# A change to a kernel

A Trainium2 kernel in Tile. Each change is traced through the code before it is run; then its result is given, and at the end why.

## The inputs

From the reference program:

~~~python
D_MODEL = 1024
BATCH = 1
SEQ = 512
DEPTH = 1
PLE_DIM = 256
RET_HEADS = 4
RET_QK_DIM = 256
RET_V_DIM = 512
RET_CHUNK = 128
MLA_HEADS = 8
MLA_NOPE_DIM = 128
MLA_ROPE_DIM = 64
MLA_QK_DIM = MLA_NOPE_DIM + MLA_ROPE_DIM
MLA_V_DIM = 128
MLA_Q_LORA = 384
MLA_KV_LORA = 256
ATTN_BLOCK = 128
D_FF = 4 * D_MODEL
ROPE_BASE = 10000.0
RMS_EPS = 1e-6
RET_QK_W = RET_HEADS * RET_QK_DIM
RET_V_W = RET_HEADS * RET_V_DIM
MLA_V_W = MLA_HEADS * MLA_V_DIM
IN_SIZES = (RET_QK_W, RET_QK_W, RET_V_W, RET_V_W, MLA_Q_LORA, MLA_KV_LORA, MLA_ROPE_DIM, D_MODEL, D_MODEL)
IN_WIDTH = sum(IN_SIZES)
kernel_name = "hybrid_retention_mla_gated_block"
_drawn_inputs = setup_inputs
def setup_inputs(seed: int = 0) -> dict:
    key = jax.random.key(seed)
    ks = jax.random.split(key, 24)
    def dense(k, shape, fan_in):
        return jax.random.normal(k, shape, jnp.float32) * (fan_in ** -0.5)
    def gain(k, n):
        return 1.0 + 0.05 * jax.random.normal(k, (DEPTH, n), jnp.float32)
    x = jax.random.normal(ks[0], (BATCH, SEQ, D_MODEL), jnp.float32)
    p = jax.random.normal(ks[1], (DEPTH, BATCH, SEQ, PLE_DIM), jnp.float32)
    offset = jax.random.randint(ks[2], (BATCH, 1), 0, 1024, dtype=jnp.int32)
    positions = offset + jnp.arange(SEQ, dtype=jnp.int32)[None, :]
    return {
        "x": x,
        "p": p,
        "positions": positions,
        "norm_mix": gain(ks[3], D_MODEL),
        "w_in": dense(ks[4], (DEPTH, D_MODEL, IN_WIDTH), D_MODEL),
        "ret_norm": gain(ks[5], RET_V_W),
        "q_lat_norm": gain(ks[6], MLA_Q_LORA),
        "kv_lat_norm": gain(ks[7], MLA_KV_LORA),
        "w_uq": dense(ks[8], (DEPTH, MLA_Q_LORA, MLA_HEADS * MLA_QK_DIM), MLA_Q_LORA),
        "w_ukv": dense(ks[9], (DEPTH, MLA_KV_LORA, MLA_HEADS * (MLA_NOPE_DIM + MLA_V_DIM)), MLA_KV_LORA),
        "q_norm": gain(ks[10], MLA_QK_DIM),
        "k_norm": gain(ks[11], MLA_QK_DIM),
        "w_br": dense(ks[12], (DEPTH, RET_V_W, D_MODEL), RET_V_W),
        "w_bm": dense(ks[13], (DEPTH, MLA_V_W, D_MODEL), MLA_V_W),
        "w_o": dense(ks[14], (DEPTH, D_MODEL, D_MODEL), D_MODEL),
        "norm_mlp": gain(ks[15], D_MODEL),
        "w_up": dense(ks[16], (DEPTH, D_MODEL, D_FF), D_MODEL),
        "w_down": dense(ks[17], (DEPTH, D_FF, D_MODEL), D_FF),
        "norm_ple": gain(ks[18], D_MODEL),
        "w_ple_gate": dense(ks[19], (DEPTH, D_MODEL, D_MODEL), D_MODEL),
        "w_ple": dense(ks[20], (DEPTH, PLE_DIM, D_MODEL), PLE_DIM),
    }
def setup_inputs(seed=0):
    import zlib
    import numpy as np
    out = dict(_drawn_inputs(seed))
    spreads = {}
    factors = {'ret_norm': 14.997,
     'q_lat_norm': 8.0,
     'kv_lat_norm': 8.0,
     'q_norm': 8.0,
     'k_norm': 8.0,
     'norm_ple': 61.116,
     'norm_mlp': 3.755}
    for name, (base, spread) in spreads.items():
        noise = np.random.default_rng([zlib.crc32(name.encode()), seed]).standard_normal(out[name].shape)
        drawn = base * np.exp(spread * noise) if base else spread * noise
        out[name] = __import__('jax').numpy.asarray(drawn.astype(out[name].dtype))
    for name, factor in factors.items():
        out[name] = (out[name] * factor).astype(out[name].dtype)
    return out
~~~

## The kernel

This version passes the check below. Parts that the changes do not touch are left out, as marked.

~~~python
from contextlib import ExitStack
import numpy as np
import concourse.bass as bass
import concourse.tile as tile
from concourse import mybir
from concourse._compat import with_exitstack
F32 = mybir.dt.float32
F32R = mybir.dt.float32r
I32 = mybir.dt.int32
AF = mybir.ActivationFunctionType
ALU = mybir.AluOpType
AX = mybir.AxisListType
P = 128
S = 512
D = 1024
RH, RQK, RV = 4, 256, 512
MH, NOPE, ROPE, VD = 8, 128, 64, 128
QL, KVL = 384, 256
QKD = NOPE + ROPE
DFF = 4096
EPS = 1e-6
O_RQ, O_RK, O_RV, O_RG, O_CQ, O_CKV, O_KR, O_GR, O_GM = 0, 1024, 2048, 4096, 6144, 6528, 6784, 6848, 7872
G_MIX, G_RET, G_QL, G_KVL, G_QN, G_QA, G_QB, G_KN, G_KR, G_MLP, G_PLE, G_N = (
    0, 8, 24, 27, 29, 30, 31, 32, 33, 34, 42, 50)
C_ID, C_MASK, C_IND, C_INVR, C_INVM, C_SGN, C_N = 0, 128, 256, 260, 261, 262, 263
NDYN, NKEEP, NW, NRAW, NDRAW, AHEAD, PREP, EARLY, PAD = 45, 16, 3, 6, 4, 1, 3, 1, 104
GROUPS = DFF // 1024
def _tiles(w, rows, cols):
    m = w[rows][:, cols]
    nk = m.shape[0] // P
    return m.reshape(nk, P, m.shape[1]).transpose(1, 0, 2).reshape(P, nk * m.shape[1])
def _rng(a, n):
    return np.arange(a, a + n)
def chunk_specs():
    spec = {}
    def add(key, name, rows, cols):
        spec[key] = (len(rows) // P * len(cols), lambda w: _tiles(w[name], rows, cols))
# ... lines 38 to 61 left out
        for key, name in (("bm", "w_bm"), ("o", "w_o"), ("pg", "w_ple_gate")):
            add((key, n), name, full, _rng(n * P, P))
    for h in range(RH):
        for key, o in (("rq", O_RQ), ("rk", O_RK)):
# ... lines 66 to 73 left out
    for kb in range(2):
        for fb in range(2):
            for q in range(RH // 2):
                for c in range(2):
                    add(("w", ("rv", q), kb, fb, c), "w_in", _rng(kb * S + c * 2 * P, 2 * P), _rng(O_RV + (2 * q + fb) * RV, RV))
            for h in range(RH):
                add(("w", ("rg", h), kb, fb, 0), "w_in", _rng(kb * S, S), _rng(O_RG + h * RV + fb * 256, 256))
    for gg in range(GROUPS):
# ... lines 82 to 90 left out
def constants():
# ... lines 92 to 97 left out
    c[:, C_INVM] = np.tile(10000.0 ** (-np.arange(32, dtype=np.float64) / 32), 4)
    c[64:96, C_SGN] = -1.0
    c[96:128, C_SGN] = 1.0
    log_g = np.log1p(-np.exp2(-5.0 - np.arange(RH)))
    diff = (np.arange(640) - 128)[None, :] - np.arange(P)[:, None]
    dec = np.where(diff >= 0, np.exp(np.maximum(diff, 0)[None] * log_g[:, None, None]), 0.0) * RQK ** -0.5
    return c, dec.astype(np.float32)
@with_exitstack
def trunk_layer(ctx: ExitStack, tc: tile.TileContext, xT, pT, pos, gains, const, decay, wstream, outT):
    nc = tc.nc
    cpool = ctx.enter_context(tc.tile_pool(name="cpool", bufs=1))
    small = ctx.enter_context(tc.tile_pool(name="small", bufs=3))
    small.tile([P, PAD], F32, tag="pad", name="pad", bufs=1)
    wpool = ctx.enter_context(tc.tile_pool(name="wpool", bufs=NW))
    keep = ctx.enter_context(tc.tile_pool(name="keep", bufs=NKEEP))
    spill = ctx.enter_context(tc.tile_pool(name="spill", bufs=1, space=bass.MemoryType.DRAM))
    head = ctx.enter_context(ExitStack())
    hpool = head.enter_context(tc.tile_pool(name="hpool", bufs=1))
    dyn = head.enter_context(tc.tile_pool(name="dyn", bufs=NDYN))
    psum = head.enter_context(tc.tile_pool(name="psum", bufs=8, space=bass.MemoryType.PSUM))
    tail = ctx.enter_context(ExitStack())
    hpool.tile([P, 128], F32, tag="pad", name="hpad")
    TT, STT, TS = nc.vector.tensor_tensor, nc.vector.scalar_tensor_tensor, nc.vector.tensor_scalar
    ACT = nc.scalar.activation
    def MM(*a, **k):
        return tc.keep_in_program_order(nc.tensor.matmul(*a, **k))
    def T(name, dtype=F32):
        return dyn.tile([P, S], dtype, tag="t", name=name)
    def K(name, dtype=F32):
        return keep.tile([P, S], dtype, tag="k", name=name)
    def B(name):
        return psum.tile([P, S], F32, tag="ps", name=name)
    def sm(name, m=4, keep=False):
        return small.tile([P, m], F32, tag=name if keep else f"s_{name}", name=name, bufs=1 if keep else 2)
    cst = cpool.tile([P, C_N], F32, tag="cst", name="cst")
    gn = cpool.tile([P, G_N], F32, tag="gn", name="gn")
    ones = cpool.tile([P, 32], F32, tag="ones", name="ones")
    maskr = hpool.tile([P, 3 * P], F32R, tag="maskr", name="maskr")
    identr = hpool.tile([P, P], F32R, tag="identr", name="identr")
    ath = hpool.tile([P, 1408], F32R, tag="ath", name="ath")
    atl = hpool.tile([P, 1408], F32R, tag="atl", name="atl")
    ident = cst[:, C_ID:C_ID + P]
    def g(col):
        return gn[:, col:col + 1]
    def at(j):
        o, n = ((640, 512), (256, 384), (1152, 256), (0, 256))[j]
        return ath[:, o:o + n], atl[:, o:o + n]
    spec = chunk_specs()
    offset, o = {}, 0
    for key, (width, _) in spec.items():
        offset[key] = o
        o += P * width
    steps, wt = [], {}
    def step(key, fn, *args):
        steps.append((key, fn, args))
    def chunk(key):
        width, o = spec[key][0], offset[key]
        fetched.add(key)
        return wstream[o:o + P * width].rearrange("(p c) -> p c", p=P)
    dw, fetched = {}, set()
    def prepare(key):
        if key[0] == "sw":
            _, blk, p, c = key
            def more(raw, kb, fb):
                nc.gpsimd.dma_start(raw, chunk(("w", blk, kb, fb, c)), accum_op=ALU.add)
            if p in (6, 4):
                return more(dw[blk, "t", c], *((0, 0) if p == 6 else (1, 0)))
            kb, fb = {1: (0, 0), 7: (0, 1), 2: (1, 0), 5: (0, 1), 3: (1, 1)}[p]
            nm = f"{blk[0]}{blk[1]}{p}{c}"
            if p == 7 and blk[0] == "dn":
                raw = tail_pool["w"].tile([P, 1024], F32, tag="draw", name="dr_" + nm, bufs=NDRAW)
            else:
                raw = wpool.tile([P, 1024], F32, tag="wraw", name="wr_" + nm, bufs=NRAW)
            nc.sync.dma_start(raw, chunk(("w", blk, kb, fb, c)))
            dw[blk, "t" if p == 7 else p, c] = raw
            if p == 7:
                more(raw, 1, 1)
            elif p == 5:
                more(raw, 0, 0)
            return
        width = spec[key][0]
        nm = "_".join(str(x) for x in key)
        raw = wpool.tile([P, width], F32, tag="wraw", name="wr_" + nm, padded_shape=[P, 1024], bufs=NRAW)
        nc.sync.dma_start(raw, chunk(key))
        dw[key] = raw
    def load_chunk(key):
        sign = 1.0
        if key[0] == "sw":
            _, blk, p, c = key
            raw = dw[blk, "t" if p in (7, 6, 4) else p, c]
            nm = f"{blk[0]}{blk[1]}{p}{c}"
            if p in (1, 4) and blk[0] != "dn":
                sign = -1.0
        else:
            raw = dw[key]
            nm = "_".join(str(x) for x in key)
        width = raw.shape[-1]
        hi = wpool.tile([P, width], F32R, tag="whi", name="wh_" + nm, padded_shape=[P, 1024])
        lo = wpool.tile([P, width], F32R, tag="wlo", name="wl_" + nm, padded_shape=[P, 1024])
        ACT(hi, raw, AF.Copy, scale=sign)
        if sign > 0:
            TT(lo, raw, hi.bitcast(F32), op=ALU.subtract)
        else:
            STT(lo, raw, sign, hi.bitcast(F32), op0=ALU.mult, op1=ALU.subtract)
        wt[key] = (hi, lo)
    def run_steps():
        order = list(dict.fromkeys(k for k, _, _ in steps if k is not None))
        rank = {k: i for i, k in enumerate(order)}
        loaded = prepared = len(wt)
        for key, fn, args in steps:
            if key is not None:
                while loaded < min(len(order), rank[key] + 1 + AHEAD):
                    if prepared == loaded:
                        prepare(order[prepared])
                        prepared += 1
                    load_chunk(order[loaded])
                    loaded += 1
                while prepared < min(len(order), rank[key] + 1 + PREP) and (tail_pool or order[prepared][0] == "sw"):
                    prepare(order[prepared])
                    prepared += 1
                fn(wt[key], *args)
            else:
                fn(*args)
        assert fetched == set(spec), fetched ^ set(spec)
    def mm3(ps, stat, mov, first, last, **k):
        (sh, sl), (mh, ml) = stat, mov
        MM(ps, sl, mh, start=first, stop=False, **k)
        MM(ps, sh, ml, start=False, stop=False, **k)
        MM(ps, sh, mh, start=False, stop=last, **k)
    def cut(pair, a, n=P):
        return pair[0][:, a:a + n], pair[1][:, a:a + n]
    def split(src, name, scale=None, hi=None, lo=None):
        hi = T(name + "h", F32R) if hi is None else hi
        lo = T(name + "l", F32R) if lo is None else lo
        if scale is None:
            ACT(hi, src, AF.Copy)
            TT(lo, src, hi.bitcast(F32), op=ALU.subtract)
        else:
            ACT(hi, src, AF.Copy, scale=scale)
            STT(lo, src, scale, hi.bitcast(F32), op0=ALU.mult, op1=ALU.subtract)
        return hi, lo
    def proj(ps, acts, w, base=0, stride=P, k0=0, k1=None):
        n = len(acts)
        for k in range(k0, n if k1 is None else k1):
            mm3(ps, cut(w, base + (k - k0) * stride), acts[k], k == 0, k == n - 1)
        return ps
    def rsqrt(y, a, m):
        t = sm(f"nt{m}", m)
        TS(y.bitcast(I32), a.bitcast(I32), 1, None, op0=ALU.logical_shift_right)
        TS(y.bitcast(I32), y.bitcast(I32), -1, 0x5F3759DF, op0=ALU.mult, op1=ALU.add)
        for _ in range(3):
            TT(t, y, y, op=ALU.mult)
            STT(t, t, -0.5, a, op0=ALU.mult, op1=ALU.mult)
            STT(y, t, 1.5, y, op0=ALU.add, op1=ALU.mult)
    def stats(st, sq, rows=P, mov=None, first=True, last=True):
        mov = ones[0:rows, 0:1] if mov is None else mov
        for b in range(4):
            MM(st[:, b], sq[0:rows, b * P:b * P + P], mov, start=first and b == 0, stop=last and b == 3,
               skip_group_check=True)
    def blocks(ps, c):
        return ps[:, 0:4 * c].rearrange("p (b c) -> p b c", c=c)
    def bcast(ps, col):
        for b in range(4):
            MM(ps[:, b * P:b * P + P], col(b).to_broadcast((P, P)), ident, is_transpose=True, start=b == 0,
               stop=b == 3, skip_group_check=True)
        return ps
    V = {}
    def aside(name, t):
        d = spill.tile([P, S], F32, tag=name, name=name + "d")
        nc.sync.dma_start(d, t)
        return d
    nc.scalar.dma_start(gn, gains)
    posi = dyn.tile([P, S], I32, tag="t", name="posi")
    nc.gpsimd.dma_start(cst, const)
    nc.gpsimd.dma_start(posi, pos.partition_broadcast(P))
    xs, xg = [], []
    for k in range(8):
        t = T(f"x{k}")
        nc.sync.dma_start(t, xT[:, k])
        xs.append(t)
        if k < 3:
            prepare(("a1", k))
            load_chunk(("a1", k))
            xg.append(split(t, f"xg{k}", g(G_MIX + k)))
    nc.vector.memset(ones, 1.0)
    nc.vector.memset(ath[:, 0:P].bitcast(F32), 0.0)
    nc.vector.memset(atl[:, 0:P].bitcast(F32), 0.0)
    nc.vector.memset(maskr.bitcast(F32), 0.0)
    def first_products(w, k):
        if k == 0:
            V["pA"] = [B(f"pA{n}") for n in range(3)]
        if k >= 3:
            xg.append(split(xs[k], f"xg{k}", g(G_MIX + k)))
        for n in range(3):
            mm3(V["pA"][n], cut(w, n * P), xg[k], k == 0, k == 7)
        ACT(xs[k], xs[k], AF.Square)
        if k:
            TT(xs[0], xs[0], xs[k], op=ALU.add)
    def latent_kv():
        V["ckv"] = [
            split(V["pA"][n], None, g(G_KVL + n), hi=K(f"ckv{n}h", F32R), lo=K(f"ckv{n}l", F32R)) for n in range(2)]
        sq = [T(f"sqkv{n}") for n in range(2)]
        for n in range(2):
            ACT(sq[n], V["pA"][n], AF.Square)
        sqk, kz = T("sqkr"), T("kz")
        ACT(sqk[0:ROPE], V["pA"][2][0:ROPE], AF.Square)
        ACT(kz, V["pA"][2], AF.Copy, scale=g(G_KR))
        TT(sq[0], sq[0], sq[1], op=ALU.add)
        V.update(sqkv=sq[0], sqkr=sqk, kz=kz)
    def latent_q(w, n):
        ps = proj(B(f"pcq{n}"), xg, w)
        V.setdefault("cq", []).append(
            split(ps, None, g(G_QL + n), hi=K(f"cq{n}h", F32R), lo=K(f"cq{n}l", F32R)))
        sq = T(f"sqcq{n}")
        ACT(sq, ps, AF.Square)
        if n:
            TT(V["sqcq"], V["sqcq"], sq, op=ALU.add)
        else:
            V["sqcq"] = sq
    def mean_rsqrt(name, st, n):
        a, r = sm(name + "a"), sm(name, keep=True)
        TS(a, st.rearrange("p b c -> p (b c)"), 1.0 / n, EPS, op0=ALU.mult, op1=ALU.add)
        rsqrt(r, a, 4)
        return r, a
    def x_stats():
        st = blocks(B("stx"), 1)
        stats(st, xs[0])
        V["rx"], _ = mean_rsqrt("rx", st, D)
        V["rx2"] = sm("rx2", keep=True)
        TT(V["rx2"], V["rx"], V["rx"], op=ALU.mult)
    def kv_stats():
        rx, rx2 = V["rx"], V["rx2"]
        pr = bcast(B("prx"), lambda b: rx[:, b:b + 1])
        V["rbc"] = T("rbc")
        ACT(V["rbc"], pr, AF.Copy)
        ps = B("stkv")
# ... lines 334 to 340 left out
        TT(rho, akv, rkv, op=ALU.mult)
        TT(rkv, rkv, rx, op=ALU.mult)
# ... lines 343 to 349 left out
    def q_stats():
        st = blocks(B("stcq"), 1)
        stats(st, V["sqcq"])
        acq, rcq = sm("acq"), sm("rcq")
        TT(acq, st[:, :, 0], V["rx2"], op=ALU.mult)
        TS(acq, acq, 1.0 / QL, EPS, op0=ALU.mult, op1=ALU.add)
        rsqrt(rcq, acq, 4)
        TT(rcq, rcq, V["rx"], op=ALU.mult)
        for i in (2, 3):
            TT(V["f2"][:, :, i], rcq, rcq, op=ALU.mult)
            TS(V["f1"][:, :, i], rcq, QKD ** -0.5, None, op0=ALU.mult)
    def trig(name, posf, inv):
        ang, kf, c_, s_ = T(name + "a"), T(name + "k"), T(name + "c"), T(name + "s")
        TS(ang, posf, inv, None, op0=ALU.mult)
        TS(kf, ang, 1.0 / (2 * np.pi), 12582912.0, op0=ALU.mult, op1=ALU.add)
        TS(kf, kf, 12582912.0, None, op0=ALU.subtract)
        rest = 2 * np.pi
        for bits in (7, 7, 7, 0):
# ... lines 368 to 375 left out
    def mask_parts():
        ACT(maskr[:, P:2 * P], cst[:, C_MASK:C_MASK + P], AF.Copy)
        ACT(identr, ident, AF.Copy)
    def sincos(ang, c_, s_):
        tc.keep_in_program_order(ACT(s_, ang, AF.Sin))
        tc.keep_in_program_order(ACT(c_, ang, AF.Sin, scale=0.5))
        ACT(c_, c_, AF.Square)
        TS(c_, c_, -2.0, 1.0, op0=ALU.mult, op1=ALU.add)
        return c_, s_
    def angles():
        posf = T("posf")
        nc.vector.tensor_copy(posf, posi)
        V["posf"] = posf
        V["am"] = trig("tm", posf, cst[:, C_INVM:C_INVM + 1])
    def tables():
        V["cm"], V["sn"] = sincos(*V["am"])
    def ret_angles():
        V["ar"] = trig("tr", V["posf"], cst[:, C_INVR:C_INVR + 1])
    def ret_sincos():
        V["cr"], V["sr"] = sincos(*V["ar"])
    def rotary_key():
        prh = bcast(B("prho"), lambda b: V["rho"][:, b:b + 1])
        t1, t2, kr, kz = T("t1"), T("t2"), T("krot"), V["kz"]
        TT(t1[0:64], kz[0:64], V["cm"][0:64], op=ALU.mult)
        STT(t2[0:64], kz[64:128], cst[64:128, C_SGN:C_SGN + 1], V["sn"][64:128], op0=ALU.mult, op1=ALU.mult)
        TT(t1[0:64], t1[0:64], t2[0:64], op=ALU.add)
        TT(kr[0:64], t1[0:64], prh[0:64], op=ALU.mult)
        TT(kr[64:128], t1[0:64], prh[0:64], op=ALU.mult)
        V["kp"] = split(kr, "kp")
    H = [dict() for _ in range(MH)]
    zm, mo = [None] * 8, [None] * MH
    def kq_head(w, h):
        for key, acts, base, gain in (("k", V["ckv"], 0, G_KN), ("q", V["cq"], 2 * P, G_QN)):
            ps = proj(B(f"p{key}{h}"), acts, w, base)
            H[h][key] = split(ps, f"{key}{h}", g(gain))
            H[h]["sq" + key] = T(f"sq{key}{h}")
            ACT(H[h]["sq" + key], ps, AF.Square)
    def value_pair(w, p):
        v = []
        for bb in range(2):
# ... lines 416 to 428 left out
    def query_rotary(w, gq):
        V["pa"] = proj(B(f"pqa{gq}"), V["cq"], w, 0, 2 * P)
        V["pb"] = proj(B(f"pqb{gq}"), V["cq"], w, P, 2 * P)
    def rotary_out(gq):
# ... lines 433 to 441 left out
        TT(o1, o1, t1, op=ALU.subtract)
        TT(o2, o2, t2, op=ALU.add)
        TT(sa, sa, sb, op=ALU.add)
        h1, l1 = split(o1, f"qr1{gq}")
        h2, l2 = split(o2, f"qr2{gq}")
        for i in range(4):
            t = dyn.tile([P, S], F32R, tag="qp", name=f"qp{gq}{i}", bufs=6)
# ... lines 449 to 452 left out
    def rotary_stats(gq):
        st = blocks(B(f"sqr{gq}"), 4)
        stats(st, V["sa"], mov=cst[:, C_IND:C_IND + 4])
        for i in range(2):
            ad = sm(f"ad{i}", 16).rearrange("p (b c) -> p b c", c=4)
            for c in range(2):
                nc.vector.tensor_copy(ad[:, :, c], V["skr"])
            TT(ad[:, :, 2:4], st[:, :, 2 * i:2 * i + 2], V["f2"][:, :, 2:4], op=ALU.mult)
            V["ad", 2 * gq + i] = ad
    def pair_sums(p):
        ps = B(f"sums{p}")
        for i, (h, key) in enumerate(((2 * p, "sqk"), (2 * p + 1, "sqk"), (2 * p, "sqq"), (2 * p + 1, "sqq"))):
            MM(ps[32 * i:32 * i + 32], ones, H[h][key], start=True, stop=True, tile_position=(0, 32 * i),
               skip_group_check=True)
        V["sums", p] = T(f"sums{p}")
        ACT(V["sums", p], ps, AF.Copy)
    def pair_stats(p):
        sums, ps = V["sums", p], B(f"st{p}")
# ... lines 471 to 483 left out
        for i in range(2):
            H[2 * p + i].update(rk=rb[:, :, i:i + 1], rq=rb[:, :, 2 + i:3 + i], nsc=nb[:, :, i])
    def head_factor(h):
        d = H[h]
        pb = bcast(B(f"pbk{h}"), lambda b: d["rk"][:, b])
        d["kf"] = T(f"kf{h}")
        ACT(d["kf"], pb, AF.Copy)
    def scores(h):
# ... lines 492 to 497 left out
        for b in range(4):
# ... lines 499 to 512 left out
            nc.vector.tensor_tensor_reduce(out=p, in0=ps[:, 0:used], in1=d["kf"][:, 0:used], scale=1.0, scalar=-3e38,
                                           op0=ALU.mult, op1=ALU.max, accum_out=mx[:, b:b + 1])
            cols.append(p)
        for b0, b1 in ((0, 2), (2, 4)):
            TT(ng[:, b0:b1], mx[:, b0:b1], d["nsc"][:, b0:b1], op=ALU.mult)
            for b in range(b0, b1):
                ACT(cols[b], cols[b], AF.Exp, bias=ng[:, b:b + 1], scale=d["rq"][:, b], accum_out=sums[:, b:b + 1])
            nc.vector.reciprocal(rs[:, b0:b1], sums[:, b0:b1])
            for b in range(b0, b1):
                TS(cols[b], cols[b], rs[:, b:b + 1], None, op0=ALU.mult)
        d["p"] = cols
    def transposes(h):
        pr = H[h]["p"]
        for nm, js, dst in (("a", (3, 1), 128), ("b", (0,), 640), ("c", (2,), 1152)):
            ps = B(f"pt{h}{nm}")
            o = 0
            for j in js:
                for b in range(j, 4):
                    MM(ps[:, o:o + P], pr[b][:, j * P:j * P + P], ident, is_transpose=True, start=o == 0,
                       stop=j == js[-1] and b == 3, skip_group_check=True)
                    o += P
            split(ps[:, 0:o], None, hi=ath[:, dst:dst + o], lo=atl[:, dst:dst + o])
    def attend(h):
        ps = B(f"mo{h}")
        for j in range(4):
            N = max(256, (4 - j) * P)
            mm3(ps[:, S - N:S], H[h]["v"][j], at(j), j == 0, j == 3)
        mo[h] = T(f"mo{h}")
        ACT(mo[h], ps, AF.Copy)
    gate_ps = {}
    def gate_m(w, n, half):
        if half == 0:
            gate_ps[n] = B(f"gm{n}")
        proj(gate_ps[n], xg, w, k0=4 * half, k1=4 * half + 4)
        if half == 1:
            t = T(f"zm{n}")
            TT(t, gate_ps[n], V["rbc"], op=ALU.mult)
            zm[n] = aside(f"zm{n}", t)
    def mo_split(h):
        mo[h] = split(mo[h], f"mos{h}", hi=K(f"mos{h}h", F32R), lo=K(f"mos{h}l", F32R))
    def branch_m(w, n):
        t = T(f"gb{n}")
        nc.sync.dma_start(t, zm[n])
        ps = proj(B(f"bm{n}"), mo, w)
        tc.keep_in_program_order(ACT(t, t, AF.Sigmoid))
        TT(t, t, ps, op=ALU.mult)
        zm[n] = aside(f"am{n}", t)
    ret, sgr, mixed = [None] * 8, [None] * 8, [None] * 8
    R = [dict(rog=[None] * 4, og=[]) for _ in range(RH)]
    xr, xn, XS = [], [], {}
    def norm_x(k):
        t = T(f"xr{k}")
        nc.sync.dma_start(t, xT[:, k])
        STT(t, t, g(G_MIX + k), V["rbc"], op0=ALU.mult, op1=ALU.mult)
        xr.append(t)
        xn.append(split(t, f"xn{k}"))
    def x_operands():
        lo_, hi_ = slice(0, 256), slice(256, 512)
        for p, k0, cs in ((1, 0, lo_), (2, 4, lo_), (4, 4, hi_)):
            XS[p] = [(xn[k0 + k][0][:, cs], xn[k0 + k][1][:, cs]) for k in range(4)]
        def keep_split(p, c, t):
            hl = split(t, None, hi=K(f"s{p}{c}h", F32R), lo=K(f"s{p}{c}l", F32R))
            XS.setdefault(p, []).extend(cut(hl, kk * 256, 256) for kk in range(2))
        ts = [T(f"sx{c}") for c in range(2)]
        for p in (7, 6, 5, 3):
            for c in range(2):
                t = T(f"sy{c}") if p == 5 else ts[c]
                for kk in range(2):
                    k, o = 2 * c + kk, t[:, kk * 256:kk * 256 + 256]
                    if p == 7:
                        TT(o, xr[k][:, hi_], xr[k][:, lo_], op=ALU.subtract)
                    elif p == 6:
                        TT(o, xr[4 + k][:, hi_], o, op=ALU.subtract)
                    elif p == 5:
                        TT(o, xr[k][:, hi_], xr[4 + k][:, hi_], op=ALU.subtract)
                    else:
                        TT(o, xr[4 + k][:, lo_], o, op=ALU.subtract)
                keep_split(p, c, t)
    CHAIN = {1: "a", 6: "a", 5: "a", 3: "a", 7: "c", 4: "c", 2: "b"}
    def seven_out(c, p, ps, name):
        if p in (1, 7, 6):
            to = {1: 11, 7: 22, 6: 21}[p]
            c[to] = T(f"{name}{to}")
            ACT(c[to], ps, AF.Copy, scale=1.0 if p == 7 else -1.0)
            return None
        if p == 3:
            return 12, ps
        to = {2: 11, 5: 22, 4: 21}[p]
        TT(c[to], c[to], ps, op=ALU.subtract if p == 4 else ALU.add)
        return to, c[to]
    rvps, rvc = {}, {}
    def ret_v(w, q, p, c):
        ch = CHAIN[p]
# ... lines 606 to 609 left out
        for k in range(2):
            for i in range(2):
                mm3(rvps[ch][i], cut(XS[p][2 * c + k], i * P), cut(w, k * S, S), p in (1, 7, 2) and c + k == 0,
                    c + k == 2, skip_group_check=True)
        if c == 1:
            for i in range(2):
                done = seven_out(rvc["c"][i], p, rvps[ch][i], f"cv{q}{i}_")
                if done:
                    blk, t = done
                    R[2 * q + blk % 10 - 1].setdefault("v", [None] * 4)[2 * (blk // 10 - 1) + i] = split(t, f"rv{q}{blk}{i}")
    def ret_qk(w, h, key, n, half=None):
        d = R[h]
        if half is None:
            ps = proj(B(f"{key}{h}{n}"), xn, w)
        else:
            if half == 0:
                d["half"] = B(f"{key}{h}{n}")
            ps = proj(d["half"], xg, w, k0=4 * half, k1=4 * half + 4)
            if half == 0:
                return
# ... lines 630 to 634 left out
        else:
            a0, b0 = d[key]
            TT(a0, a0, a, op=ALU.subtract)
            TT(b0, b0, b, op=ALU.add)
            if half is not None:
                TT(a0, a0, V["rbc"], op=ALU.mult)
                TT(b0, b0, V["rbc"], op=ALU.mult)
            d[key] = (split(a0, f"{key}x{h}"), split(b0, f"{key}y{h}"))
    def ret_scores(h):
        d = R[h]
        dec = hpool.tile([P, 640], F32, tag="dec", name=f"dec{h}")
        tc.keep_in_program_order(nc.sync.dma_start(dec, decay[h]))
        for j in range(4):
            N = max(256, (4 - j) * P)
            ps = B(f"rs{h}{j}")
            for c in range(2):
                mm3(ps[:, 0:N], cut(d["rk"][c], j * P), cut(d["rq"][c], S - N, N), c == 0, c == 1)
            s32 = T(f"s{h}{j}")
            d0 = P + S - N - j * P
            TT(s32[:, 0:N], ps[:, 0:N], dec[:, d0:d0 + N], op=ALU.mult)
            split(s32[:, 0:N], None, hi=at(j)[0], lo=at(j)[1])
    def ret_attend(h):
        d = R[h]
        for m in range(4):
            ps = B(f"ro{h}{m}")
            for j in range(4):
                N = max(256, (4 - j) * P)
                mm3(ps[:, S - N:S], cut(d["v"][j], m * P), at(j), j == 0, j == 3)
            t, sq = T(f"og{h}{m}"), T(f"sqo{h}{m}")
            ACT(t, ps, AF.Copy, scale=g(G_RET + 4 * h + m))
            d["og"].append(t)
            ACT(sq, ps, AF.Square)
            if m:
                TT(d["sq"], d["sq"], sq, op=ALU.add)
            else:
                d["sq"] = sq
    def ret_stats(h):
        st = blocks(B(f"so{h}"), 1)
        stats(st, R[h]["sq"])
        R[h]["r"], _ = mean_rsqrt(f"ro{h}", st, RV)
    def ret_factor(h):
        r = R[h]["r"]
        R[h]["bc"] = bcast(B(f"pbo{h}"), lambda b: r[:, b:b + 1])
        for m in range(4):
            TT(R[h]["og"][m], R[h]["og"][m], R[h]["bc"], op=ALU.mult)
    rgps = {}
    def ret_gate(w, h, p):
        ch, d = CHAIN[p], R[h]
        if p in (1, 7, 2):
            rgps[ch] = B(f"rg{h}{p}")
        ps = rgps[ch]
        for o in range(2):
            for k in range(4):
                mm3(ps[:, o * 256:o * 256 + 256], cut(w, k * 256 + o * P), XS[p][k], p in (1, 7, 2) and o + k == 0,
                    o == 1 and k == 3, skip_group_check=True)
        done = seven_out(d.setdefault("z", {}), p, ps, f"z{h}_")
        if done:
            blk, z = done
            sg = T(f"sg{h}{blk}")
            tc.keep_in_program_order(ACT(sg, z, AF.Sigmoid))
            if blk == 12:
                d["z"][12] = T(f"z{h}_12")
            TT(d["z"][blk], z, sg, op=ALU.mult)
    def ret_gated(h):
        d = R[h]
        for m in range(4):
            for r in range(2):
                cs, z = slice(r * 256, r * 256 + 256), d["z"][10 * (r + 1) + 1 + m // 2]
                TT(d["og"][m][:, cs], d["og"][m][:, cs], z[:, m % 2 * 256:m % 2 * 256 + 256], op=ALU.mult)
            d["rog"][m] = split(d["og"][m], f"rog{h}{m}")
    def branch_r(w, h, half):
        for i in range(2):
            n = 2 * half + i
            ps = proj(B(f"br{h}{n}"), R[h]["rog"], w, i * P, 2 * P)
            if h < RH - 1:
                t = T(f"rt{h}{n}")
                ACT(t, ps, AF.Copy)
                if h == 0:
                    ret[n] = aside(f"ret{n}", t)
                else:
                    nc.gpsimd.dma_start(ret[n], t, accum_op=ALU.add)
            else:
                TT(ret[n], ret[n], ps, op=ALU.add)
    def reload(n):
        for l, nm in ((ret, "re"), (zm, "ze")):
            t = T(f"{nm}{n}")
            nc.sync.dma_start(t, l[n])
            l[n] = t
    def gate_r(w, n, half=None):
        if half is None:
            ps = proj(B(f"gr{n}"), xn, w)
        else:
            if half == 0:
                gate_ps["r", n] = B(f"gr{n}")
            ps = proj(gate_ps["r", n], xg, w, k0=4 * half, k1=4 * half + 4)
            if half == 0:
                return
# ... lines 732 to 736 left out
    def mix(n):
        if n < EARLY:
            ACT(sgr[n], sgr[n], AF.Sigmoid)
        TT(ret[n], ret[n], sgr[n], op=ALU.mult)
        TT(ret[n], ret[n], zm[n], op=ALU.add)
        mixed[n] = split(ret[n], f"mix{n}")
    x2g, x3g = [], [None] * 8
    x2d = spill.tile([P, 8, S], F32, tag="x2d", name="x2d")
    tail_pool = {}
    def out_proj(w, n):
        t = T(f"xr{n}")
        nc.sync.dma_start(t, xT[:, n])
        ps = proj(B(f"wo{n}"), mixed, w)
        TT(t, t, ps, op=ALU.add)
        nc.sync.dma_start(x2d[:, n], t)
        x2g.append(split(t, f"x2g{n}", g(G_MLP + n), hi=K(f"x2g{n}h", F32R), lo=K(f"x2g{n}l", F32R)))
        sq = T(f"sq2{n}") if n else keep.tile([P, S], F32, tag="sum", name="sq2", bufs=1)
        ACT(sq, t, AF.Square)
# ... lines 755 to 758 left out
    def open_tail():
        head.close()
        t = tail.enter_context
        tail_pool["a"] = t(tc.tile_pool(name="tacts", bufs=1, reuse_waits="tile"))
        tail_pool["w"] = t(tc.tile_pool(name="tw", bufs=NDRAW, reuse_waits="tile"))
        tail_pool["p"] = t(tc.tile_pool(name="tpsum", bufs=4, space=bass.MemoryType.PSUM, reuse_waits="tile"))
        V["stx2"] = PP("stx2")
    def PP(name):
        return tail_pool["p"].tile([P, 2, S], F32, tag="pp", name=name)
    def A(name, shape, tag, bufs, dtype=F32):
        return tail_pool["a"].tile([P, *shape], dtype, tag=tag, name=name, bufs=bufs)
    def token_stats(name, key):
        st = blocks((V["stx2"] if name == "x2" else PP("st" + name))[:, 0], 1)
        stats(st, V[key])
        V["r" + name], _ = mean_rsqrt("r" + name, st, D)
    def token_factor(name):
        pb = bcast(PP("pb" + name)[:, 0], lambda b: V["r" + name][:, b:b + 1])
        V["bc" + name] = keep.tile([P, S], F32, tag="bc", name="bc" + name, bufs=1)
        ACT(V["bc" + name], pb, AF.Copy)
    up_ps, F, X = {}, {}, {}
    def up(w, gg, n):
        if n % 2 == 0:
            up_ps[gg, n // 2] = PP(f"up{gg}{n}")
        proj(up_ps[gg, n // 2][:, n % 2], x2g, w)
    def up_out(gg, pair):
        if pair % 2 == 0:
            F[gg, pair // 2] = A(f"f{gg}{pair // 2}", (4, S), "f", 4)
        u, ps = F[gg, pair // 2][:, pair % 2 * 2:pair % 2 * 2 + 2], up_ps[gg, pair]
        for i in range(2):
            STT(u[:, i], ps[:, i], 0.0, V["bcx2"], op0=ALU.max, op1=ALU.mult)
        ACT(u, u, AF.Square)
    def xsplit(gg, p, src, scale=None):
        hi = A(f"ch{gg}{p}", (4, 256), "ch", 3, F32R)
        lo = A(f"cl{gg}{p}", (4, 256), "cl", 3, F32R)
        X[gg, p] = split(src, None, scale, hi=hi, lo=lo)
    def combine(gg, p):
        f1, f2 = F[gg, 0], F[gg, 1]
        a11, a21, a12, a22 = f1[:, :, 0:256], f1[:, :, 256:512], f2[:, :, 0:256], f2[:, :, 256:512]
        def tmp(nm):
            return A(f"{nm}_{gg}", (4, 256), "cs", 2)
        if p == 1:
            xsplit(gg, p, a11, -1.0)
        elif p == 7:
            X["s"] = tmp("s")
            TT(X["s"], a21, a11, op=ALU.subtract)
            xsplit(gg, p, X["s"])
        elif p in (6, 3):
            TT(X["s"], a22 if p == 6 else a12, X["s"], op=ALU.subtract)
            xsplit(gg, p, X["s"])
# ... lines 808 to 817 left out
    def down(w, gg, p, c):
        if c == 0:
            dps[p] = dps[onto[p]] if p in onto else PP(f"dn{gg}{p}")
        hi, lo = X[gg, p]
        for k in range(2):
            for i in range(2):
                cs = slice(i * P, i * P + P)
                mm3(dps[p][:, i], (hi[:, 2 * c + k, cs], lo[:, 2 * c + k, cs]), cut(w, k * S, S),
                    p not in onto and c + k == 0, c + k == 2, skip_group_check=True)
    def down_out(gg, p):
        if "d" not in dps:
            dps["d"] = [A(f"d{h}", (2, D), "d", 2) for h in range(2)]
        d = dps["d"]
        c11, c12, c21, c22 = d[0][:, :, 0:S], d[0][:, :, S:D], d[1][:, :, 0:S], d[1][:, :, S:D]
        to, sign = {1: (c11, -1), 7: (c22, 1), 6: (c21, -1), 2: (c11, 1), 5: (c22, 1), 4: (c21, -1), 3: (c12, 1)}[p]
        if gg == 0 and p in (1, 7, 6, 3):
            ACT(to, dps[p], AF.Copy, scale=float(sign))
        else:
            TT(to, to, dps[p], op=ALU.add if sign > 0 else ALU.subtract)
    def ple_in():
        t = A("praw", (2, S), "cs", 2)
        nc.sync.dma_start(t, pT)
        V["pph"] = A("pph", (2, S), "pph", 1, F32R)
        V["ppl"] = A("ppl", (2, S), "ppl", 1, F32R)
        split(t, None, hi=V["pph"], lo=V["ppl"])
    pw, x3 = [], []
    def ple(w, n):
        if n % 2 == 0:
            V["pw"] = A(f"pw{n // 2}", (4, S), "f", 4)
        t, ps = V["pw"][:, n % 2 * 2:n % 2 * 2 + 2], PP(f"pw{n}")
        for i in range(2):
            proj(ps[:, i], [(V["pph"][:, k], V["ppl"][:, k]) for k in range(2)], w, (n % 2 * 2 + i) * P, 4 * P)
        ACT(t, ps, AF.Copy)
        pw.extend([t[:, 0], t[:, 1]])
    def reload_x2():
        for j in range(2):
            t = A(f"x3{j}", (4, S), "x3" if j else "f", 1 if j else 4)
            nc.sync.dma_start(t, x2d[:, 4 * j:4 * j + 4])
            x3.append(t)
    def turn(n):
        ps, t = PP(f"tr{n}"), x3[n // 2][:, n % 2 * 2:n % 2 * 2 + 2]
# ... lines 859 to 862 left out
        TT(t, t, ps, op=ALU.add)
        for i in range(2):
            x3g[2 * n + i] = split(t[:, i], None, g(G_PLE + 2 * n + i), hi=K(f"x3g{2 * n + i}h", F32R),
                                   lo=K(f"x3g{2 * n + i}l", F32R))
        sq = A(f"sq3{n}", (2, S), "cs", 2)
        ACT(sq, t, AF.Square)
        if n == 0:
# ... lines 870 to 872 left out
        if n == 3:
            V["sq3"] = keep.tile([P, S], F32, tag="sum", name="sq3", bufs=1)
            TT(V["sq3"], V["sq3p"][:, 0], V["sq3p"][:, 1], op=ALU.add)
    pg_ps = {}
    def ple_gate(w, n, part=None, cuts=1):
        N = S // cuts
        if n not in pg_ps:
            pg_ps[n] = [PP(f"pg{n}{c}")[:, 0, 0:N] for c in range(cuts)]
        for c, ps in enumerate(pg_ps[n]):
            for k in range(8) if part is None else range(4 * part, 4 * part + 4):
                mm3(ps, cut(w, k * P), cut(x3g[k], c * N, N), k == 0, k == 7)
    def ple_out(n):
        N = S // len(pg_ps[n])
        z = A(f"zg{n}", (S,), "z", 2)
        for c, ps in enumerate(pg_ps[n]):
            cs = slice(c * N, c * N + N)
            TT(z[:, cs], ps, V["bcx3"][:, cs], op=ALU.mult)
            ACT(z[:, cs], z[:, cs], AF.Sigmoid)
            TT(z[:, cs], z[:, cs], pw[n][:, cs], op=ALU.mult)
            TT(z[:, cs], z[:, cs], x3[n // 4][:, n % 4, cs], op=ALU.add)
            nc.sync.dma_start(outT[n * P:n * P + P, cs], z[:, cs])
    fillers = [(("gm", n, half), gate_m, n, half) for n in range(8) for half in range(2)]
    fillers += [((key, 0, n, half), ret_qk, 0, key, n, half) for key in ("rq", "rk") for n in range(2) for half in range(2)]
    fillers += [(("gr", n, half), gate_r, n, half) for n in range(EARLY) for half in range(2)]
    def fill(n=1):
        for _ in range(n):
            if fillers and fillers[0][0] is None:
                step(*fillers.pop(0))
            if fillers:
                step(*fillers.pop(0))
    for k in range(8):
        step(("a1", k), first_products, k)
    step(None, latent_kv)
    step(("cq", 0), latent_q, 0)
# ... lines 907 to 911 left out
    step(("cq", 2), latent_q, 2)
    fill(2)
    step(None, rotary_key)
    step(None, q_stats)
    step(("v", 0), value_pair, 0)
    step(("qr", 0), query_rotary, 0)
    step(("kq", 0), kq_head, 0)
    step(None, mask_parts)
    step(("kq", 1), kq_head, 1)
    step(None, rotary_out, 0)
    fill(3)
    step(None, rotary_stats, 0)
    step(None, pair_sums, 0)
    fill(1)
    step(None, pair_stats, 0)
    fill(2)
    step(None, ret_angles)
    step(None, ret_sincos)
    step(None, head_factor, 0)
    step(None, head_factor, 1)
    for h in range(MH):
        p, more = h // 2, h + 2 < MH
        step(None, scores, h)
        if h % 2 == 0:
            if more:
                step(("kq", h + 2), kq_head, h + 2)
            else:
                fill(2)
            if h:
                step(None, attend, h - 1)
            if more:
                step(("kq", h + 3), kq_head, h + 3)
            else:
                fill(1)
            if h == 2:
                step(("qr", 1), query_rotary, 1)
            step(None, transposes, h)
            if h == 2:
                step(None, rotary_out, 1)
            fill(1)
        else:
            if more:
                if h == 3:
                    step(None, rotary_stats, 1)
                step(None, pair_sums, p + 1)
                step(("v", p + 1), value_pair, p + 1)
                step(None, pair_stats, p + 1)
            else:
                fill(1)
            step(None, attend, h - 1)
            fill(1)
            step(None, transposes, h)
            if more:
                step(None, head_factor, h + 1)
                step(None, head_factor, h + 2)
            fill(1)
        for i in range(3 if h >= 6 else 0):
            step(None, mo_split, 3 * (h - 6) + i)
    fill(1)
    step(None, attend, MH - 1)
    step(None, mo_split, MH - 2)
    fill(len(fillers))
    step(None, mo_split, MH - 1)
    for n in range(8):
        step(("bm", n), branch_m, n)
        step(None, norm_x, n)
    step(None, x_operands)
    for h in range(RH):
        for key in ("rq", "rk"):
            for n in range(2 if h else 0):
                step((key, h, n), ret_qk, h, key, n)
        left = [(("br", h - 1, k), branch_r, h - 1, k) for k in range(4 if h else 0)]
        for p in (1, 7, 2, 6, 5, 4, 3) if h % 2 == 0 else ():
            for c in range(2):
                step(("sw", ("rv", h // 2), p, c), ret_v, h // 2, p, c)
            if left:
                step(*left.pop(0))
        for st in left:
            step(*st)
        for p in (1, 7):
            step(("sw", ("rg", h), p, 0), ret_gate, h, p)
        step(None, ret_scores, h)
        for p in (2, 6):
            step(("sw", ("rg", h), p, 0), ret_gate, h, p)
        step(None, ret_attend, h)
        step(("sw", ("rg", h), 5, 0), ret_gate, h, 5)
        step(None, ret_stats, h)
        for p in (4, 3):
            step(("sw", ("rg", h), p, 0), ret_gate, h, p)
        step(None, ret_factor, h)
        step(None, ret_gated, h)
    for n in range(8):
        step(None, reload, n)
    for n in range(EARLY, EARLY + 2):
        step(("gr", n), gate_r, n)
    for k in range(4):
        step(("br", RH - 1, k), branch_r, RH - 1, k)
        step(None, mix, 2 * k)
        for n in (EARLY + 2 * k + 2, EARLY + 2 * k + 3):
            if n < 8:
                step(("gr", n), gate_r, n)
        step(None, mix, 2 * k + 1)
    for n in range(8):
        step(("o", n), out_proj, n)
    step(None, open_tail)
    def up_pair(gg, pair):
        for n in (2 * pair, 2 * pair + 1):
            step(("up", gg, n), up, gg, n)
            if (gg, n) == (0, 0):
                step(None, token_stats, "x2", "sq2")
            elif (gg, n) == (0, 1):
                step(None, token_factor, "x2")
        step(None, up_out, gg, pair)
# ... lines 1025 to 1029 left out
    for gg in range(GROUPS):
        u = 0
        for p in seq if gg + 1 < GROUPS else [1, 7, 2, "u", 6, "u", 5, 4, 3]:
# ... lines 1033 to 1044 left out
            if p != 3:
                step(None, combine, gg, order[i + 1])
            elif gg + 1 < GROUPS:
                step(None, combine, gg + 1, 1)
            if gg == GROUPS - 1 and p == 6:
# ... lines 1050 to 1073 left out
def _host(inputs):
# ... lines 1075 to 1077 left out
    def cols(a):
        return np.ascontiguousarray(a.reshape(-1, P).T)
    qa, qb = v["q_norm"][128:160], v["q_norm"][160:192]
    ka, kb = v["k_norm"][128:160], v["k_norm"][160:192]
    gains = np.concatenate([
        cols(v["norm_mix"]), cols(v["ret_norm"]), cols(v["q_lat_norm"]), cols(v["kv_lat_norm"]),
        v["q_norm"][:128, None], np.tile(qa, 4)[:, None], np.tile(qb, 4)[:, None],
        v["k_norm"][:128, None], np.concatenate([ka, kb, kb, ka])[:, None],
        cols(v["norm_mlp"]), cols(v["norm_ple"])], axis=1)
    const, dec = constants()
    stream = np.concatenate([fn(w).reshape(-1) for _, fn in chunk_specs().values()])
    return {
        "xT": np.ascontiguousarray(x.T.reshape(8, P, S).transpose(1, 0, 2)),
        "pT": np.ascontiguousarray(np.asarray(inputs["p"])[0, 0].T.reshape(2, P, S).transpose(1, 0, 2)),
        "pos": np.ascontiguousarray(np.asarray(inputs["positions"])[0]),
        "gains": np.ascontiguousarray(gains),
        "const": const,
        "decay": dec,
        "wstream": stream,
    }
def kernel(**inputs):
    import concourse.bacc as _bacc
    from concourse.bass_utils import run_bass_kernel_spmd as _run
    arrays = _host(inputs)
    nc = _bacc.Bacc("TRN2", target_bir_lowering=False, num_devices=1)
    args = [nc.dram_tensor(n, a.shape, mybir.dt.from_np(a.dtype), kind="ExternalInput").ap() for n, a in arrays.items()]
    args.append(nc.dram_tensor("outT", (D, S), F32, kind="ExternalOutput").ap())
    with tile.TileContext(nc) as tc:
        trunk_layer(tc, *args)
    r = _run(nc, [arrays], core_ids=[0])
    return np.ascontiguousarray(r.results[0]["outT"].T)[None]
~~~

## The check

Each version is built for the chip and then run in the instruction-level simulator with its race detector on. The run must end, and the outputs must be finite and agree with the reference within bounds. A version can fail by a data race, a semaphore race, a deadlock, NaN or inf, wrong values, a read of memory that it has not written, or a refusal by the build. The simulator fills memory that was never written with NaN and refuses most reads of bytes that still belong to an earlier tile. Tile gives a tile its slot at its first write; tiles of one tag take their slots in the order in which the code first writes them, while other ready work may be reordered; a deadlock over slots is found when the kernel is built.

## Change 1, to the kernel above

~~~diff
--- before.py
+++ after.py
@@ -178,7 +178,7 @@
         width = spec[key][0]
         nm = "_".join(str(x) for x in key)
         raw = wpool.tile([P, width], F32, tag="wraw", name="wr_" + nm, padded_shape=[P, 1024], bufs=NRAW)
-        nc.sync.dma_start(raw, chunk(key))
+        tc.keep_in_program_order(nc.sync.dma_start(raw, chunk(key))) if key[0] == "a1" else nc.sync.dma_start(raw, chunk(key))
         dw[key] = raw
     def load_chunk(key):
         sign = 1.0
@@ -203,7 +203,7 @@
     def run_steps():
         order = list(dict.fromkeys(k for k, _, _ in steps if k is not None))
         rank = {k: i for i, k in enumerate(order)}
-        loaded = prepared = len(wt)
+        loaded, prepared = len(wt), len(dw)
         for key, fn, args in steps:
             if key is not None:
                 while loaded < min(len(order), rank[key] + 1 + AHEAD):
@@ -264,21 +264,22 @@
     V = {}
     def aside(name, t):
         d = spill.tile([P, S], F32, tag=name, name=name + "d")
-        nc.sync.dma_start(d, t)
+        nc.gpsimd.dma_start(d, t)
         return d
-    nc.scalar.dma_start(gn, gains)
     posi = dyn.tile([P, S], I32, tag="t", name="posi")
-    nc.gpsimd.dma_start(cst, const)
-    nc.gpsimd.dma_start(posi, pos.partition_broadcast(P))
     xs, xg = [], []
     for k in range(8):
-        t = T(f"x{k}")
-        nc.sync.dma_start(t, xT[:, k])
-        xs.append(t)
-        if k < 3:
+        xs.append(T(f"x{k}"))
+        tc.keep_in_program_order(nc.scalar.dma_start(xs[k], xT[:, k]))
+        if k == 0:
+            tc.keep_in_program_order(nc.scalar.dma_start(gn, gains))
+        if k < 6:
             prepare(("a1", k))
-            load_chunk(("a1", k))
-            xg.append(split(t, f"xg{k}", g(G_MIX + k)))
+    tc.keep_in_program_order(nc.sync.dma_start(cst, const))
+    tc.keep_in_program_order(nc.sync.dma_start(posi, pos.partition_broadcast(P)))
+    for k in range(3):
+        load_chunk(("a1", k))
+        xg.append(split(xs[k], f"xg{k}", g(G_MIX + k)))
     nc.vector.memset(ones, 1.0)
     nc.vector.memset(ath[:, 0:P].bitcast(F32), 0.0)
     nc.vector.memset(atl[:, 0:P].bitcast(F32), 0.0)
@@ -566,28 +567,30 @@
         STT(t, t, g(G_MIX + k), V["rbc"], op0=ALU.mult, op1=ALU.mult)
         xr.append(t)
         xn.append(split(t, f"xn{k}"))
-    def x_operands():
+    def x_operand(p):
         lo_, hi_ = slice(0, 256), slice(256, 512)
-        for p, k0, cs in ((1, 0, lo_), (2, 4, lo_), (4, 4, hi_)):
+        if p in (1, 2, 4):
+            k0, cs = {1: (0, lo_), 2: (4, lo_), 4: (4, hi_)}[p]
             XS[p] = [(xn[k0 + k][0][:, cs], xn[k0 + k][1][:, cs]) for k in range(4)]
-        def keep_split(p, c, t):
-            hl = split(t, None, hi=K(f"s{p}{c}h", F32R), lo=K(f"s{p}{c}l", F32R))
-            XS.setdefault(p, []).extend(cut(hl, kk * 256, 256) for kk in range(2))
-        ts = [T(f"sx{c}") for c in range(2)]
-        for p in (7, 6, 5, 3):
-            for c in range(2):
-                t = T(f"sy{c}") if p == 5 else ts[c]
-                for kk in range(2):
-                    k, o = 2 * c + kk, t[:, kk * 256:kk * 256 + 256]
-                    if p == 7:
-                        TT(o, xr[k][:, hi_], xr[k][:, lo_], op=ALU.subtract)
-                    elif p == 6:
-                        TT(o, xr[4 + k][:, hi_], o, op=ALU.subtract)
-                    elif p == 5:
-                        TT(o, xr[k][:, hi_], xr[4 + k][:, hi_], op=ALU.subtract)
-                    else:
-                        TT(o, xr[4 + k][:, lo_], o, op=ALU.subtract)
-                keep_split(p, c, t)
+            return
+        if p == 7:
+            V["sx"] = [T(f"sx{c}") for c in range(2)]
+        XS[p] = []
+        for c in range(2):
+            t = T(f"sy{c}") if p == 5 else V["sx"][c]
+            for kk in range(2):
+                k, o = 2 * c + kk, t[:, kk * 256:kk * 256 + 256]
+                if p == 7:
+                    TT(o, xr[k][:, hi_], xr[k][:, lo_], op=ALU.subtract)
+                elif p == 6:
+                    TT(o, xr[4 + k][:, hi_], o, op=ALU.subtract)
+                elif p == 5:
+                    TT(o, xr[k][:, hi_], xr[4 + k][:, hi_], op=ALU.subtract)
+                else:
+                    TT(o, xr[4 + k][:, lo_], o, op=ALU.subtract)
+            new = T if p == 7 else K
+            hl = split(t, None, hi=new(f"s{p}{c}h", F32R), lo=new(f"s{p}{c}l", F32R))
+            XS[p].extend(cut(hl, kk * 256, 256) for kk in range(2))
     CHAIN = {1: "a", 6: "a", 5: "a", 3: "a", 7: "c", 4: "c", 2: "b"}
     def seven_out(c, p, ps, name):
         if p in (1, 7, 6):
@@ -672,11 +675,6 @@
         st = blocks(B(f"so{h}"), 1)
         stats(st, R[h]["sq"])
         R[h]["r"], _ = mean_rsqrt(f"ro{h}", st, RV)
-    def ret_factor(h):
-        r = R[h]["r"]
-        R[h]["bc"] = bcast(B(f"pbo{h}"), lambda b: r[:, b:b + 1])
-        for m in range(4):
-            TT(R[h]["og"][m], R[h]["og"][m], R[h]["bc"], op=ALU.mult)
     rgps = {}
     def ret_gate(w, h, p):
         ch, d = CHAIN[p], R[h]
@@ -701,7 +699,13 @@
             for r in range(2):
                 cs, z = slice(r * 256, r * 256 + 256), d["z"][10 * (r + 1) + 1 + m // 2]
                 TT(d["og"][m][:, cs], d["og"][m][:, cs], z[:, m % 2 * 256:m % 2 * 256 + 256], op=ALU.mult)
-            d["rog"][m] = split(d["og"][m], f"rog{h}{m}")
+    def ret_factor(h):
+        d, r = R[h], R[h]["r"]
+        bc = bcast(B(f"pbo{h}"), lambda b: r[:, b:b + 1])
+        for m in range(4):
+            TT(d["og"][m], d["og"][m], bc, op=ALU.mult)
+            new = K if m < 2 else T
+            d["rog"][m] = split(d["og"][m], None, hi=new(f"rog{h}{m}h", F32R), lo=new(f"rog{h}{m}l", F32R))
     def branch_r(w, h, half):
         for i in range(2):
             n = 2 * half + i
@@ -945,41 +949,55 @@
                 fill(1)
             if h == 2:
                 step(("qr", 1), query_rotary, 1)
+            if h == 0:
+                fill(1)
             step(None, transposes, h)
             if h == 2:
                 step(None, rotary_out, 1)
-            fill(1)
-        else:
+            if h:
+                fill(1)
+        else:
+            if more:
+                step(None, pair_sums, p + 1)
+                step(("v", p + 1), value_pair, p + 1)
+            else:
+                fill(1)
+            step(None, attend, h - 1)
             if more:
                 if h == 3:
                     step(None, rotary_stats, 1)
-                step(None, pair_sums, p + 1)
-                step(("v", p + 1), value_pair, p + 1)
                 step(None, pair_stats, p + 1)
-            else:
-                fill(1)
-            step(None, attend, h - 1)
             fill(1)
             step(None, transposes, h)
+            fill(1)
             if more:
                 step(None, head_factor, h + 1)
                 step(None, head_factor, h + 2)
-            fill(1)
         for i in range(3 if h >= 6 else 0):
             step(None, mo_split, 3 * (h - 6) + i)
     fill(1)
     step(None, attend, MH - 1)
     step(None, mo_split, MH - 2)
     fill(len(fillers))
+    step(None, norm_x, 0)
+    step(None, norm_x, 1)
     step(None, mo_split, MH - 1)
     for n in range(8):
         step(("bm", n), branch_m, n)
-        step(None, norm_x, n)
-    step(None, x_operands)
+        if n < 2:
+            step(None, norm_x, 2 + n)
+        elif n == 2:
+            step(None, x_operand, 7)
+        elif n < 7:
+            step(None, norm_x, n + 1)
+    for p in (1, 2, 6, 5, 4, 3):
+        step(None, x_operand, p)
     for h in range(RH):
         for key in ("rq", "rk"):
             for n in range(2 if h else 0):
                 step((key, h, n), ret_qk, h, key, n)
+                if (key, n) == ("rq", 0):
+                    step(None, ret_factor, h - 1)
         left = [(("br", h - 1, k), branch_r, h - 1, k) for k in range(4 if h else 0)]
         for p in (1, 7, 2, 6, 5, 4, 3) if h % 2 == 0 else ():
             for c in range(2):
@@ -998,12 +1016,13 @@
         step(None, ret_stats, h)
         for p in (4, 3):
             step(("sw", ("rg", h), p, 0), ret_gate, h, p)
-        step(None, ret_factor, h)
         step(None, ret_gated, h)
     for n in range(8):
         step(None, reload, n)
     for n in range(EARLY, EARLY + 2):
         step(("gr", n), gate_r, n)
+        if n == EARLY:
+            step(None, ret_factor, RH - 1)
     for k in range(4):
         step(("br", RH - 1, k), branch_r, RH - 1, k)
         step(None, mix, 2 * k)
~~~

### Trace

1. The hunks in order.
 - `prepare`: the `a1` load on sync is kept in program order (tag `wraw`, 6 slots).
 - `run_steps`: `prepared` starts at `len(dw)`.
 - `aside`: the store to the DRAM spill moves from sync to gpsimd.
 - Start: `xs` and `gn` load on scalar, `cst` and `posi` on sync; six `a1` chunks are prepared, three loaded.
 - `x_operands` becomes `x_operand(p)`; the p = 7 splits go to tag `t` (45 slots) instead of `k` (16).
 - `ret_factor` now follows `ret_gated`; it makes `rog`, with m < 2 in tag `k`.
 - - Steps: fills, `attend`, `rotary_stats`, `pair_stats`, `norm_x`, `x_operand` and `ret_factor` move.

2. Prefetch counters. `prepare` runs for a1 0..5, filling all six `wraw` slots, and `load_chunk` runs for 0..2, so `loaded` = 3 and `prepared` = 6.
 - Key a1,0: `loaded < 2` is false.
 - Key a1,2: 3 < 4, and 6 == 3 is false, so chunk 3 loads from `dw`.
 - Key a1,5: 6 < 7 with both counters 6, so chunk 6 is prepared into the slot freed by chunk 0's `ACT(hi...)` and `TT(lo...)`.
 - The second loop needs a "sw" key or `tail_pool`; neither holds yet. Later the counters behave as before. No chunk is fetched twice or skipped.

3. Can the kept order on sync block? The chain is a1 0..5, `cst`, `posi`, a1 6, a1 7, and later `dec`. Only a1 6 and 7 wait for slots, released by conversions that need neither `gn` nor a later sync transfer. On scalar the kept transfers precede every kept Sin and Sigmoid. `posi` is int32 to int32 and `cst` F32 to F32, so neither casts; the Trainium skill ties casts and accumulation to GpSimd, and these two plain loads do neither. `gn` is written before `split(xs[k], ..., g(...))` in program order. This closes.

4. Spill on gpsimd. `ret[n]` is stored by `aside`, then receives `accum_op=ALU.add`. Could the accumulate overtake the store? The Trainium skill warns that an accumulating DMA is ordered with another access only by the earlier semaphore. Here `d` is a pool tile, so Tile tracks the write-after-write and adds the wait; likewise `nc.sync.dma_start(t, zm[n])` is a tracked read. Stores and accumulates start from finished tiles, so no queue cycle appears.

5. `x_operand` values. `norm_x` 0 and 1 run before the loop, 2 and 3 at n = 0 and 1, so at n = 2 `x_operand(7)` finds `xr[0..3]`. Then n = 3..6 give 4..7, and p = 1, 2, 6, 5, 4, 3 follow. The chain through `V["sx"]` is 7, then 6, then 3, as before; 5 uses `sy`. `XS[p]` receives c = 0 then c = 1, giving the index `2 * c + k` that `ret_v` reads. Each `XS[p]` exists before head 0.

6. Tag `k`, 16 slots. `mos` holds 16 until the last `branch_m`. Then p = 6, 5, 3 take 3 × 2 × 2 = 12, and `rog` m = 0, 1 take 4: exactly 16. Does head 1's `rog` meet a full tag? `ret_factor(1)` sits in iteration 2 after ("rq", 2, 0), while all `branch_r(0)` steps sit in iteration 1, so head 0's four slots are free. At the end the 12 die with head 3's gates and the 4 with `branch_r(3)`, before `x2g` takes 16.

7. Tag `t` before the retention loop. Live at the second `sy`: `rbc` 1, `cr`/`sr` 2, head 0 `rq`/`rk` 8, an assumed 1 for `sgr[0]` (`gate_r` is partly left out), `xr` 8, `xn` 16, `sx` 2, s7 4, `sy` 2, which is 44. A `gb` tile makes 45 and frees itself. It fits.

8. Tag `t` at head 0. The base is `xn` 16, s7 4, `rq`/`rk` 8, `cr`/`sr` 2, `sgr` 1 = 31. At p = 4: 31 + 8 of `v` + `c21` 2 + 4 = 45. Then `c21` goes, leaving 43, and p = 3 wants 4: i = 0 reaches 45 and i = 1 finds nothing free. Is that a deadlock? Slots return when `ret_scores(0)` has read `rq`/`rk`. Those matmuls are next in the kept order after gate p = 1 and 7, which need weights; both need PSUM, no `t` tile. Banks: the waiting `rvps["a"][1]` 1, gate chains a and c 2, `rs` 4: seven of eight. Weight conversion uses `wpool` tags. So the score matmuls can run ahead, release eight slots, and the i = 1 split, `z` tiles and `s32` follow. The build must find this order; readiness permits it.

9. Correction to a plain live count, which would call step 8 fatal: it ignores that here the order of first writes within tag `t` does not hold back those in `psum`, which is another tag. The same holds at `ret_attend(0)`: base 23 + `v` 16 + `z` 3 = 42, then `og0`, `sq`, `og1` reach 45. Its matmuls need four `ro` banks beside two gate chains, six in all, so they finish and free head 0's eight `v` slots.

10. Heads 1 to 3. After `ret_gated(0)`: 23 + 8 `v` + 4 `og` = 35. `ret_factor(0)` sends m = 0, 1 to `k`, freeing two `og`, so m = 2, 3 swap in place: 4 `rog`. With `rq`/`rk` that is 43, against 19 + 8 + 8 + 8 = 43 before. Temporaries in `ret_qk` are partly left out. Head 2: 35, at p = 6 43 plus 2 `rt` = 45, then `branch_r` frees 4, and p = 3 repeats step 8. Before `branch_r(3)`: 16 + 1 + 16 reloads + 4 = 37, plus new gates; it has room.

11. `ret_factor` after `ret_gated`. `og` is multiplied by z and then by the broadcast r: a commuted product. `R[h]["r"]` has its own tag per head with one buffer, so its longer life into the next iteration holds up no other tile. For head 3 the factor step comes at n == EARLY, ahead of every `branch_r(3)`. `bc` now is a local PSUM tile read by four VectorE operations with one PSUM input each, which is legal.

12. Attention order. `rotary_stats(1)` still precedes `pair_stats(2)`, and `pair_sums` precedes both. `attend(h-1)` still reads `ath`/`atl` before `transposes(h)` rewrites them. `head_factor(h+1)` follows `pair_stats`. The number of fills is the same, and an open gate bank holds one of eight. Bodies of `scores`, `value_pair` and `pair_stats` are partly left out; the order of their steps around printed producers stays sound.

13. Weighing. No race or wrong index was found. The riskiest new access is the p = 7 split living in tag `t`, and the lines that close it are the kept-order score matmuls, which free `rq`/`rk` without a `t` tile, with `rog` m < 2 moved to `k`. The remaining risk is a slot deadlock at build in step 8. The expected result is a pass.

Verdict before the run: it passes the check (chance of passing: 77 in 100).

### Result

The version passed the check. It also gave the right result on a Trainium2 chip.

## Why change 1 passed

A near version deadlocked:

~~~text
DeadlockException: Deadlock detected!
Tile rka11_3896 (needed by I-3898, InstTensorTensor from kernel.py::634) is waiting for a slot of tag 't' of pool 'dyn' (bufs=45); all of that tag's slots are held by gr0_2627, rka10_3861, rkb10_3862, rog00h_3763, rog00l_3764, rog01h_3769, rog01l_3770, rog02h_3775, rog02l_3776, rog03h_3781, rog03l_3782, rqx1h_3822, rqx1l_3823, rqy1h_3826, rqy1l_3827, rv0120h_3342, rv0120l_3343, rv0121h_3346, rv0121l_3347, rv0220h_3250, rv0220l_3251, rv0221h_3255, rv0221l_3256, s70h_2776, s70l_2777, s71h_2782, s71l_2783, trc_940, trs_941, xn0h_2632, xn0l_2633, xn1h_2639, xn1l_2640, xn2h_2687, xn2l_2688, xn3h_27 [cut]
[cut]
~~~

From that version to this one:

~~~diff
--- before.py
+++ after.py
@@ -676,9 +676,4 @@
         stats(st, R[h]["sq"])
         R[h]["r"], _ = mean_rsqrt(f"ro{h}", st, RV)
-    def ret_factor(h):
-        r = R[h]["r"]
-        R[h]["bc"] = bcast(B(f"pbo{h}"), lambda b: r[:, b:b + 1])
-        for m in range(4):
-            TT(R[h]["og"][m], R[h]["og"][m], R[h]["bc"], op=ALU.mult)
     rgps = {}
     def ret_gate(w, h, p):
@@ -705,5 +700,11 @@
                 cs, z = slice(r * 256, r * 256 + 256), d["z"][10 * (r + 1) + 1 + m // 2]
                 TT(d["og"][m][:, cs], d["og"][m][:, cs], z[:, m % 2 * 256:m % 2 * 256 + 256], op=ALU.mult)
-            d["rog"][m] = split(d["og"][m], f"rog{h}{m}")
+    def ret_factor(h):
+        d, r = R[h], R[h]["r"]
+        bc = bcast(B(f"pbo{h}"), lambda b: r[:, b:b + 1])
+        for m in range(4):
+            TT(d["og"][m], d["og"][m], bc, op=ALU.mult)
+            new = K if m < 2 else T
+            d["rog"][m] = split(d["og"][m], None, hi=new(f"rog{h}{m}h", F32R), lo=new(f"rog{h}{m}l", F32R))
     def branch_r(w, h, half):
         for i in range(2):
@@ -998,5 +999,4 @@
                 if (key, n) == ("rq", 0):
                     step(None, ret_factor, h - 1)
-                    step(None, ret_gated, h - 1)
         left = [(("br", h - 1, k), branch_r, h - 1, k) for k in range(4 if h else 0)]
         for p in (1, 7, 2, 6, 5, 4, 3) if h % 2 == 0 else ():
@@ -1017,4 +1017,5 @@
         for p in (4, 3):
             step(("sw", ("rg", h), p, 0), ret_gate, h, p)
+        step(None, ret_gated, h)
     for n in range(8):
         step(None, reload, n)
@@ -1023,5 +1024,4 @@
         if n == EARLY:
             step(None, ret_factor, RH - 1)
-            step(None, ret_gated, RH - 1)
     for k in range(4):
         step(("br", RH - 1, k), branch_r, RH - 1, k)
~~~

The point that decides is head 1's second key product. The change moves the p = 7 splits into tag `t` (`new = T if p == 7 else K`), adding four long-lived tiles. The line that pays for them is `new = K if m < 2 else T` in `ret_factor`: four `rog` tiles go to `k`, where they fill 16 slots with the twelve splits of p = 6, 5, 3.

The near version kept all eight `rog` in `t`. Its message shows gr0, two rk, eight rog, four rq, eight rv, four s7, trc and trs: 29. The rest of the list is `xn`; completing it to 16 (the tail is cut) gives 45, and `rka11` finds no slot.

The `rog` slots return only after every `branch_r(0)` product. These eight outputs need eight PSUM banks, while the rk product likely still holds one, waiting for `rka11`; each `rt` tile also queues behind `rka11` in tag `t`. That is the likely cycle; the message names only the waiting tile and the holders.

Here 41 slots are held at that write. `rka11` and `rkb11` make 43, and the splits reach 44 by the printed lines. The deciding rule, slots taken at first write in code order within a tag, is Tile's.

The trace in hindsight. The forecast was right. Step 10 decided it: moving `rog` m = 0, 1 to `k` leaves 43 after head 1's rq/rk, and step 6's count of exactly 16 in `k` stands.

Step 3 is false in "Only a1 6 and 7 wait for slots": `dec` has one buffer in `hpool`, so each later head's kept transfer waits for a slot too, as it did before the change. Step 7 is false in "rbc 1" and "`xr` 8": the last printed reader of `rbc` is `norm_x(7)`, before p = 5, and the c = 0 pass of p = 5 is the last to read `xr[0]` and `xr[1]`, so 41, not 44, by the printed lines. It also assumed the `sgr[0]` tile, since `gate_r` is partly left out; the message's gr0 confirms one.

Step 8's doubt is settled by the pass: 31 + 16 = 47 exceeds 45, yet the build found the score matmuls' release. Step 10 left `ret_qk` temporaries open; the pass settles that they fit. Step 12 leaned on left-out bodies.

To carry over. When a change moves long-lived tiles into a shared slot tag, recount that tag at each later head's peak, and check whether the tiles' last readers need PSUM banks or slots that come after the blocked write.
